# A change to a kernel

A Trainium2 kernel in raw Bass. Each change is traced through the code before it is run; then its result is given, and at the end why.

## The inputs

From the reference program:

~~~python
D_MODEL = 1024
BATCH = 1
SEQ = 1024
DEPTH = 2
DEC_BATCH = 8
DEC_SEQ = 4
PAST_LEN = 4096
PAGE_SIZE = 128
D_HEAD = 64
H_SB = 8
H_DSA = 8
KV_DSA = 2
H_IDX = 8
D_IDX = 64
DSA_TOPK = 256
Q_BLOCK = 128
ROPE_THETA = 10000.0
RK_N = 64
RK_H = D_MODEL // RK_N
RK_DECAY_LORA = 64
RK_AAA_LORA = 64
RK_GATE_LORA = 160
RK_GN_EPS = 64e-5
D_FF = 2816
CONV_W = 3
NORM_EPS = 1e-6
N_ATT_LAYERS = (DEPTH + 1) // 2
N_RWKV_LAYERS = DEPTH // 2
ATT_WIDTH = (H_SB + H_DSA) * D_HEAD
SPLIT_SIZES = (H_SB * D_HEAD, H_SB * D_HEAD, H_SB * D_HEAD,
               H_DSA * D_HEAD, KV_DSA * D_HEAD, KV_DSA * D_HEAD,
               H_IDX * D_IDX, D_IDX, H_IDX)
SPLIT_POINTS = [int(s) for s in np.cumsum(SPLIT_SIZES)[:-1]]
ATT_IN = int(sum(SPLIT_SIZES))
kernel_name = 'sb_dsa_rwkv7_convffn_step'
~~~

The reference program's inputs, by name, type and shape:

~~~text
x_prompt: float32 [1, 1024, 1024]
x_sample: float32 [8, 4, 1024]
cache_sb_k: float32 [1, 320, 128, 8, 64]
cache_sb_v: float32 [1, 320, 128, 8, 64]
cache_dsa_k: float32 [1, 320, 128, 2, 64]
cache_dsa_v: float32 [1, 320, 128, 2, 64]
cache_idx_k: float32 [1, 320, 128, 64]
page_table: int32 [8, 32]
state_wkv: float32 [1, 8, 16, 64, 64]
state_shift: float32 [1, 8, 1024]
state_ffn_conv: float32 [2, 8, 2, 5632]
norm_mix_pre: float32 [2, 1024]
norm_mix_post: float32 [2, 1024]
norm_ffn_pre: float32 [2, 1024]
norm_ffn_post: float32 [2, 1024]
att_w_in: float32 [1, 1024, 2888]
att_w_out: float32 [1, 1024, 1024]
rk_mix: float32 [1, 6, 1024]
rk_w_r: float32 [1, 1024, 1024]
rk_w_k: float32 [1, 1024, 1024]
rk_w_v: float32 [1, 1024, 1024]
rk_w_o: float32 [1, 1024, 1024]
rk_w0: float32 [1, 1024]
rk_w1: float32 [1, 1024, 64]
rk_w2: float32 [1, 64, 1024]
rk_a0: float32 [1, 1024]
rk_a1: float32 [1, 1024, 64]
rk_a2: float32 [1, 64, 1024]
rk_g1: float32 [1, 1024, 160]
rk_g2: float32 [1, 160, 1024]
rk_k_k: float32 [1, 1024]
rk_k_a: float32 [1, 1024]
rk_r_k: float32 [1, 16, 64]
rk_ln_w: float32 [1, 1024]
rk_ln_b: float32 [1, 1024]
ffn_w_up: float32 [2, 1024, 5632]
ffn_conv_w: float32 [2, 3, 5632]
ffn_conv_b: float32 [2, 5632]
ffn_w_down: float32 [2, 2816, 1024]
~~~

## The kernel

This version passes the check below. Parts that the changes do not touch are left out, as marked.

~~~python
from contextlib import ExitStack
import concourse.bass as bass
from concourse import mybir
F32 = mybir.dt.float32
BF16 = mybir.dt.bfloat16
I32 = mybir.dt.int32
ACT = mybir.ActivationFunctionType
ALU = mybir.AluOpType
AX = mybir.AxisListType
P = 128
D = 1024
KD = D // P
SEQ = 1024
NT = SEQ // P
NB, NQ = 8, 4
NS = NB * NQ
T = SEQ + NS
NCH = 3
CW = T // NCH
# ... lines 20 to 22 left out
DH = 64
HP = 4
D_FF = 2816
KF = D_FF // P
EPS = 1e-6
FILL = -1e30
TOPK = 256
LOW = -3e38
OFF_KA, OFF_VA, OFF_QB, OFF_KB, OFF_VB, OFF_QI, OFF_KI, OFF_WI = 512, 1024, 1536, 2048, 2176, 2304, 2816, 2880
class Link:
    def __init__(self, eng, sem):
        self.eng, self.sem, self.base, self.n, self.start = eng, sem, 0, 0, 0
    def __call__(self, ins):
        ins.then_inc(self.sem, 1)
        self.n += 1
        self.eng.wait_ge(self.sem, self.base + self.n)
    def enter(self, i, per):
        self.start = self.base + self.n
        self.base, self.n = i * per + self.start, 0
    def leave(self, times, per):
        assert self.n == per, (self.n, per)
        self.base, self.n = self.start + times * per, 0
class Stage:
    def __init__(self, nc, name):
        self.nc, self.name, self.sems = nc, name, []
# ... lines 48 to 50 left out
    def sb(self, name, shape, dt=F32):
        return self.ctx.enter_context(self.nc.sbuf_tensor(f"{self.name}_{name}", shape, dt))
    def ps(self, name, shape, dt=F32):
        return self.ctx.enter_context(self.nc.psum_tensor(f"{self.name}_{name}", shape, dt))
    def sem(self, name):
        s = self.nc.alloc_semaphore(f"{self.name}_{name}")
        self.sems.append(s)
        return s
# ... lines 59 to 102 left out
        raw = [s.ps(f"raw{i}", [P, KD, P]) for i in range(2)]
        even = [s.ps(f"even{i}", [P, KD, P]) for i in range(2)]
        loaded = [s.sem(f"loaded{t}") for t in range(NT + 1)]
        (gained, tabled, followed, squared, rooted, inverted, normed, turned, even_turned, copied, even_copied) = (s.sem(x) for x in (
            "gained", "tabled", "followed", "squared", "rooted", "inverted", "normed", "turned", "even_turned", "copied", "even_copied"))
# ... lines 108 to 206 left out
def stage_project(nc, K, name, rounds, hT, A, w, done_too=None, junk=None):
    with Stage(nc, name) as s:
        cos, sin, half = K.tables
        acc = [s.ps(f"acc{u}", [P, NCH, 512]) for u in range(2)]
        w_loaded = [s.sem(f"w_loaded{u}") for u in range(2)]
        product, taken, steps = s.sem("product"), s.sem("taken"), s.sem("steps")
# ... lines 213 to 339 left out
    at = sum((t + 1) * P for t in CHOOSING if t < qt)
# ... lines 341 to 344 left out
        kept = [free[:, i * SEQ:(i + 1) * SEQ] for i in range(3)]
        prod = [s.ps(f"prod{i}", [P, 1024]) for i in range(3)]
        product, relued, weighed, turned, laid, followed = (s.sem(x) for x in ("product", "relued", "weighed", "turned", "laid", "followed"))
# ... lines 348 to 408 left out
        self.done = 0
# ... lines 410 to 416 left out
        at = sum((qt + 1) * P for qt in CHOOSING[:t])
# ... lines 418 to 432 left out
        first = 3 + self.n
# ... lines 434 to 436 left out
        bit, at = 30 - (r - first) // self.PER, (r - first) % self.PER
# ... lines 438 to 456 left out
def stage_stick_prompt(nc, K, A, oT):
    steps = [(i, qc, lt) for i in range(HP) for qc in range(2) for lt in range(qc * 4 + 3, -1, -1)]
    M = len(steps)
    R = 3
    first = [m for m in range(M) if steps[m][2] == steps[m][1] * 4 + 3]
# ... lines 462 to 473 left out
        (z_ready, exp_r, capped, ln_r, sp_ready, masked, added, summed, w_ready, w_masked, w_used, o_taken, zeroed) = (s.sem(x) for x in (
            "z_ready", "exp", "capped", "ln", "sp_ready", "masked", "added", "summed", "w_ready", "w_masked", "w_used", "o_taken", "zeroed"))
# ... lines 476 to 621 left out
        (product, masked_r, negated, expd, inverted, scaled, p_turned, p_taken_a, p_taken_v, o_ready, o_taken, laid) = (s.sem(x) for x in (
            "product", "masked", "negated", "expd", "inverted", "scaled", "p_turned", "p_taken_a", "p_taken_v", "o_ready", "o_taken", "laid"))
# ... lines 624 to 634 left out
            def multiply(u):
                qt, p = units[u]
                if u >= 2:
                    pe.wait_ge(masked_r, u - 1)
                h = order(p)
                r, g = h % 4, h // 4
                rows = slice(g * DH, g * DH + DH)
                for a in range(0, width(qt), 512):
                    b = min(a + 512, width(qt))
                    last = pe.matmul(prod[u % 2][:, a:b], A.qb[rows, r, qt * P:(qt + 1) * P], A.kb[rows, 0, a:b], start=True, stop=True)
                last.then_inc(product, 1)
# ... lines 646 to 786 left out
    steps = []
    for half in range(2):
# ... lines 789 to 1057 left out
def stage_index_sample(nc, K, A, I, own):
# ... lines 1059 to 1061 left out
    CH = G * PAGE
    HK = CH // 2
# ... lines 1064 to 1069 left out
        ring = s.sb("ring", [P, NR, G, DH])
# ... lines 1071 to 1078 left out
        acc = [s.ps(f"acc{i}", [P, 512]) for i in range(2)]
        misc = acc[1]
        (built, laid, small, small_taken, steps, turned, copied, product, relued, chunk_done, chunk_taken) = (
            s.sem(x) for x in ("built", "laid", "small", "small_taken", "steps", "turned", "copied", "product",
                               "relued", "chunk_done", "chunk_taken"))
# ... lines 1084 to 1243 left out
def stage_sparse_sample(nc, K, A, I, O, oT):
# ... lines 1245 to 1247 left out
    CH = G * PAGE
# ... lines 1249 to 1254 left out
    with Stage(nc, "ssparse") as s:
# ... lines 1256 to 1266 left out
        acc = [s.ps(f"acc{i}", [P, 512]) for i in range(2)]
# ... lines 1268 to 1314 left out
        def _(pe):
# ... lines 1316 to 1331 left out
            def logits(g):
# ... lines 1333 to 1340 left out
                pe.matmul(acc[g % 2][:, :], bias_rows(half), bias[:, c * CH:(c + 1) * CH], start=False, stop=True,
                          skip_group_check=True).then_inc(x_prod, 1)
# ... lines 1343 to 1361 left out
            def values(half, c):
# ... lines 1363 to 1366 left out
                for u in range(G if c < NC else 1):
                    for b4 in range(4):
                        dst = o[b4 * NS:(b4 + 1) * NS, 0:P]
                        at = u * P + b4 * NS
                        if c == NC:
                            if b4 == 0:
                                pe.wait_ge(new_v, 16)
                            last = pe.matmul(dst, turned_w[0:NQ, n % 2, at:at + NS], vnew[:, half * 4 + b4, :], start=False, stop=True,
                                             skip_group_check=True)
# ... lines 1376 to 1382 left out
                        last = pe.matmul(dst, turned_w[:, n % 2, at:at + NS], vring(v % VR)[:, u, :], start=(c == 0 and u == 0), stop=False,
                                         skip_group_check=True)
# ... lines 1385 to 1456 left out
        def _(dve):
            link = Link(dve, steps)
# ... lines 1459 to 1519 left out
class Lead:
# ... lines 1521 to 1530 left out
            self.mixed = s.sem("mixed")
    def store(self, act):
        if self.keep:
            src, dram, dram_new = self.keep
# ... lines 1535 to 1561 left out
def stage_linear(nc, K, name, src, kt, loads, n, dst, lead=None, first=None, follow=None):
    per = min(n, 2)
    with Stage(nc, name) as s:
        w = [first if u == 0 and first is not None else s.sb(f"w{u}", [P, kt, P]) for u in range(per)]
        acc = [s.ps(f"acc{u}", [P, NCH, 512]) for u in range(per)]
        w_loaded = [s.sem(f"w_loaded{u}") for u in range(per)]
        product, taken, followed = s.sem("product"), s.sem("taken"), s.sem("followed")
# ... lines 1569 to 1573 left out
        def _(sp):
# ... lines 1575 to 1585 left out
            if follow:
# ... lines 1587 to 1589 left out
                sp.wait_ge(followed, 16 * len(follow))
# ... lines 1591 to 1595 left out
        def _(pe):
            lead.turn(pe, K)
            with pe.Fori(0, n // per) as i:
                for u in range(per):
                    pe.wait_ge(w_loaded[u], 16 * n_loads * (i + 1))
# ... lines 1601 to 1607 left out
                    last.then_inc(product, 1)
        @block.vector
        def _(dve):
            dve.sem_inc(taken, per)
            lead.mix(dve)
            lead.copy(dve)
            with dve.Fori(0, n // per) as i:
                for u in range(per):
                    dve.wait_ge(product, per * i + u + 1)
                    out = dst[:, bass.ds(per * i + u, 1), :].rearrange("p o (c n) -> p (o c) n", c=NCH)
                    dve.tensor_copy(out, chunks(acc[u])).then_inc(taken, 1)
def column_loads(w, kt):
    W = w.rearrange("(k p) n -> p k n", p=P)
    return lambda i: [(W[:, :, bass.ds(i * P, P)], slice(0, P), slice(0, kt))]
def attention_out_loads(w):
    W = w[0:HP * P].rearrange("(k p) n -> p k n", p=P)
    S = w[HP * P:].rearrange("(g r d) n -> g d r n", g=2, r=HP)
# ... lines 1625 to 1627 left out
class Taps:
    def __init__(self, conv_w, conv_b, state, taps, stateT):
        self.conv_w, self.conv_b, self.state, self.taps, self.stateT = conv_w, conv_b, state, taps, stateT
# ... lines 1631 to 1638 left out
    def turn(self, pe, K, acc):
        M = 2 * KF
# ... lines 1641 to 1646 left out
    def take(self, dve, acc):
        dve.wait_ge(self.turned, 1)
        dve.tensor_copy(self.taps[:, :, :].rearrange("p j m -> p (j m)"), acc[:, 2, 0:8 * KF])
        dve.tensor_copy(self.stateT.rearrange("p (u m) n -> p u (m n)", u=2), acc[:, 0:2, 0:KF * 16]).then_inc(self.taken, 1)
class Ends:
    def __init__(self, last_u, out_p, out_s, dst):
        self.last_u, self.out_p, self.out_s = last_u, out_p, out_s
        self.rows = dst[:, 2:KD, :].rearrange("p k t -> p (k t)")
    def allocate(self, s):
        self.turned, self.taken, self.stored = s.sem("ends_turned"), s.sem("ends_taken"), s.sem("ends_stored")
    def turn(self, pe, K, acc):
        for g in range(2 * KF // 4):
            if g >= NCH:
                pe.wait_ge(self.taken, g - NCH + 1)
            for m in range(4):
                last = pe.transpose(acc[0:18, g % NCH, m * P:(m + 1) * P], self.last_u[:, g * 4 + m, :], K.ident[:, :])
            last.then_inc(self.turned, 1)
    def take(self, dve, acc):
        for g in range(2 * KF // 4):
            dve.wait_ge(self.turned, g + 1)
            dve.tensor_copy(self.rows[0:18, g * 512:(g + 1) * 512], acc[0:18, g % NCH, :]).then_inc(self.taken, 1)
    def store(self, act):
# ... lines 1669 to 1677 stand in the diff
        acc = [s.ps(f"acc{u}", [P, NCH, 512]) for u in range(2)]
        power = [s.ps(f"power{i}", [P, 512]) for i in range(2)]
        w_loaded = [s.sem(f"w_loaded{u}") for u in range(2)]
        (product, taken, squared, summed, gained, fetched, rooted, inverted, spread, scaled, added, spread_taken, followed) = (s.sem(x) for x in (
            "product", "taken", "squared", "summed", "gained", "fetched", "rooted", "inverted", "spread", "scaled", "added", "spread_taken",
            "followed"))
        n_loads = len(loads(0))
        for part in (taps, ends):
            if part:
                part.allocate(s)
        block = s.block()
        @block.sync
        def _(sp):
            if first is not None:
                sp.sem_inc(w_loaded[0], 16 * n_loads)
            for n in range(KD):
                if n > 0 or first is None:
                    if n >= 2:
                        sp.wait_ge(product, n - 1)
                    for dram, rows, ks in loads(n):
                        sp.dma_start(w[n % 2][rows, ks, :], dram).then_inc(w_loaded[n % 2], 16)
                if n == 1:
                    with nc.allow_non_contiguous_dma(reason="8 KiB of gains, one per partition"):
# ... lines 1701 to 1716 stand in the diff
                pe.matmul(bank[:, :], K.zeros16[:, 0:P], K.zeros16[:, :], start=True, stop=False, skip_group_check=True)
            def sums(i, n):
                pe.wait_ge(squared, KD * i + n + 1)
                for c in range(NCH):
                    last = pe.matmul(power[i][32 * c:32 * c + 32, 0:CW], K.ones[:, 0:32], square[:, n % 2, c * CW:(c + 1) * CW], start=False,
                                     stop=(n == KD - 1), skip_group_check=True)
                last.then_inc(summed, 1)
            def spread_rows(i):
                pe.wait_ge(inverted, i + 1)
                for c in range(NCH):
                    last = pe.matmul(acc[i][:, c, 0:CW], K.ones[32 * c:32 * c + 1, :], inverse[i][32 * c:32 * c + 1, :], start=True, stop=True)
                last.then_inc(spread, 1)
            for n in range(KD):
                pe.wait_ge(w_loaded[n % 2], 16 * n_loads * (n // 2 + 1))
                if n == 1 and ends:
                    ends.turn(pe, K, acc[1])
                    pe.wait_ge(ends.taken, 2 * KF // 4)
                if n >= 2:
# ... lines 1735 to 1741 stand in the diff
                    sums(0, n - 1)
            sums(0, KD - 1)
            pe.wait_ge(taken, KD)
            spread_rows(0)
            if taps:
                taps.turn(pe, K, acc[1])
            if gain_next is not None:
                for k in range(KD):
                    sums(1, k)
                if taps:
                    pe.wait_ge(taps.taken, 1)
                spread_rows(1)
        @block.scalar
        def _(act):
# ... lines 1756 to 1763 left out
            act.activation(inverse[0][0:96, :], power[0][0:96, 0:CW], ACT.Sqrt, bias=K.eps[0:96, 0:1], scale=1.0 / D).then_inc(rooted, 1)
            if gain_next is not None:
                for k in range(KD):
                    act.wait_ge(added, k + 1)
                    act.wait_ge(summed, KD + k - 1)
                    act.activation(square[:, k % 2, :], x_out[:, k, :], ACT.Square).then_inc(squared, 1)
                act.wait_ge(summed, 2 * KD)
                act.activation(inverse[1][0:96, :], power[1][0:96, 0:CW], ACT.Sqrt, bias=K.eps[0:96, 0:1], scale=1.0 / D).then_inc(rooted, 1)
                act.wait_ge(spread, 2)
                act.activation(row3(K.rstd[:, :]), chunks(acc[1]), ACT.Copy).then_inc(spread_taken, 1)
        @block.vector
        def _(dve):
            if ends:
                ends.take(dve, acc[1])
            for n in range(KD):
                dve.wait_ge(product, n + 1)
                if n == 2 and ends:
                    dve.wait_ge(ends.stored, 32)
# ... lines 1782 to 1785 left out
            dve.wait_ge(gained, 16 if gain_next is None else 32)
            if fetch is not None:
                dve.wait_ge(fetched, 16)
            dve.wait_ge(spread, 1)
            def add(k):
                dve.wait_ge(scaled, k + 1)
                dve.tensor_tensor(x_out[:, k, :], x_in[:, k, :], dst[:, k, :], ALU.add).then_inc(added, 1)
            for k in range(KD):
                dve.scalar_tensor_tensor(out=row3(dst[:, k, :]), in0=row3(dst[:, k, :]), scalar=gcol[:, k:k + 1], in1=chunks(acc[0]),
                                         op0=ALU.mult, op1=ALU.mult).then_inc(scaled, 1)
                if k >= 1:
                    add(k - 1)
                if k == 4 and taps:
                    taps.take(dve, acc[1])
            add(KD - 1)
# ... lines 1801 to 1894 stand in the diff
    def __init__(self, nc, c, K, I, O, layer):
        self.nc, self.K, self.I, self.O, self.layer = nc, K, I, O, layer
        self.stack = c.enter_context(ExitStack())
        tensor = self.stack.enter_context
# ... lines 1899 to 1904 stand in the diff
    def follow(self):
        return [(self.w_up[:, :, :], up_first(self.I.ffn_w_up[self.layer]))]
    def run(self, x, h, gain_next):
        nc, K, I, O, layer = self.nc, self.K, self.I, self.O, self.layer
# ... lines 1909 to 1920 stand in the diff
        rows = s.sb("rows", [P, 2, D])
        tp = [s.ps(f"tp{i}", [P, KD, P]) for i in range(2)]
        turned, taken = s.sem("turned"), s.sem("taken")
        stored = [s.sem(f"stored{i}") for i in range(2)]
        block = s.block()
        @block.tensor
        def _(pe):
            for t in range(NT + 1):
                n = P if t < NT else NS
# ... lines 1930 to 1953 left out
CHUNK = 64
# ... lines 1955 to 1961 left out
def stage_rwkv_vectors(nc, K, I, x, h, xx, V, E, B, prev, O, follow):
    n_vec = len(VECTORS)
    with Stage(nc, "vec") as s:
# ... lines 1965 to 1967 left out
        ends = s.sb("ends", [P, KD, 1 + NB])
# ... lines 1969 to 1972 left out
        made, spread, followed, scaled, shifted = (s.sem(n) for n in ("made", "spread", "followed", "scaled", "shifted"))
        loaded, turned, taken, picked, stored = (s.sem(x) for x in ("loaded", "turned", "taken", "picked", "stored"))
        block = s.block()
        src = [I.rk_mix[0][j] for j in range(6)] + [x[0] for x in (I.rk_w0, I.rk_a0, I.rk_k_k, I.rk_k_a)]
# ... lines 1977 to 1985 left out
        def _(sp):
# ... lines 1987 to 1989 left out
            for dst_w, dram in follow:
                sp.dma_start(dst_w, dram).then_inc(followed, 16)
# ... lines 1992 to 1995 left out
            sp.dma_start(O.shift_p[0], last_row[0:1, :]).then_inc(stored, 16)
            sp.dma_start(O.shift_s[0], last_row[1:1 + NB, :]).then_inc(stored, 16)
            sp.wait_ge(stored, 32)
            sp.wait_ge(spread, 16 * (NCH - 1))
# ... lines 2000 to 2041 left out
def stage_lora(nc, K, name, m, w1, second, rank, inner, bias, outer, dst, lead, follow=()):
    parts = [(a, min(P, rank - a)) for a in range(0, rank, P)]
    with Stage(nc, name) as s:
        w2 = s.sb("w2", [P, len(parts), D])
        t = [K.rstd if i == 0 else s.sb(f"t{i}", [P, T]) for i in range(len(parts))]
        acc = [s.ps(f"acc{i}", [P, NCH, 512]) for i in range(2)]
        loaded, product, taken, followed = s.sem("loaded"), s.sem("product"), s.sem("taken"), s.sem("followed")
# ... lines 2049 to 2098 left out
def sums_of_heads(pe, E, bank, k, src):
    for c in range(NCH):
        last = pe.matmul(bank[32 * c:32 * c + 16, 0:CW], E[:, k, :], src[:, c * CW:(c + 1) * CW], start=False, stop=(k == KD - 1),
                         skip_group_check=True)
# ... lines 2103 to 2105 left out
        last = pe.matmul(bank3[:, c, 0:CW], B[32 * c:32 * c + 16, k, :], rows[32 * c:32 * c + 16, :], start=True, stop=True)
    return last
def stage_keys(nc, K, V, E, B, k_, a_, kk, bb, kf, S):
    VK, VA = VECTORS.index("k_k"), VECTORS.index("k_a")
    with Stage(nc, "keys") as s:
# ... lines 2111 to 2115 left out
        (squared, summed, rooted, steps, kf_half, kk_made, bb_made, spread_made, turned, row_taken, stored_row) = (s.sem(x) for x in (
            "squared", "summed", "rooted", "steps", "kf_half", "kk_made", "bb_made", "spread_made", "turned", "row_taken",
            "stored_row"))
# ... lines 2119 to 2172 left out
        def _(dve):
            link = Link(dve, steps)
# ... lines 2175 to 2198 left out
def stage_recurrence(nc, K, I, S, O, yrow, y, scratch):
    H = 16
    C2 = 2 * CHUNK
    with Stage(nc, "scan") as s:
        rate, bb, kf, v, L, minus = (s.sb(x, [P, KD, P]) for x in ("rate", "bb", "kf", "v", "L", "exp_minus"))
        AR = s.sb("AR", [P, 3, KD, P])
# ... lines 2205 to 2218 left out
        U = s.ps("u", [P, 8, 512])
        names = ("r", "rate", "kk", "bb", "kf", "v")
        QR = DH // 4
        new = {n: spare[:, 4 * D + i * NQ * DH:4 * D + (i + 1) * NQ * DH].rearrange("p (q j) -> p q j", q=NQ) for i, n in enumerate(names)}
# ... lines 2223 to 2632 left out
        def _(dve):
# ... lines 2634 to 2662 left out
            def take_big(t, q):
# ... lines 2664 to 2667 left out
                for a in range(2):
                    bank = U[:, 4 + q % 2 * 2 + a, :].rearrange("p (k j x n) -> p k j x n", k=2, j=2, x=2)
# ... lines 2670 to 2693 left out
            def take_transitions(t):
                for n in range(2):
                    dve.wait_ge(g_made, 2 * t + n + 1)
                    ks = slice(4 * n, 4 * n + 4)
                    for c in range(2):
                        bank = U[:, 6 - 2 * n + c, :].rearrange("p (k x n) -> p k x n", k=4, x=2)
# ... lines 2700 to 2745 left out
            done = 0
            for t in range(NT + 1):
# ... lines 2748 to 2752 left out
                done = some(done, sample_share(t, 0))
                for l in range(1, NLV):
# ... lines 2755 to 2770 left out
                    done = some(done, sample_share(t, l))
# ... lines 2772 to 2774 left out
def stage_rwkv_out(nc, K, S, V, E, B, yrow, r, kf, y, follow):
    VR, VW, VB = (VECTORS.index(x) for x in ("r_k", "ln_w", "ln_b"))
    with Stage(nc, "gn") as s:
# ... lines 2778 to 2782 left out
        rstd, bonus = s.sb("rstd", [P, CW]), s.sb("bonus", [P, CW])
# ... lines 2784 to 2848 left out
        def _(act):
# ... lines 2850 to 2859 left out
            act.activation(bonus[0:96, :], dot[0:96, 0:CW], ACT.Copy).then_inc(bonus_taken, 1)
        @block.vector
        def _(dve):
# ... lines 2863 to 2866 left out
            dve.tensor_copy(y[:, :, SEQ:T], mid[1][:, 0, 0:KD * NS].rearrange("p (k n) -> p k n", k=KD)).then_inc(row_taken, 1)
# ... lines 2868 to 2873 left out
            dve.reciprocal(rstd[0:96, :], rstd[0:96, :]).then_inc(inverted, 1)
            def scale(k):
                dve.wait_ge(rstd_spread, k + 1)
                dve.wait_ge(moved, KD)
                dve.scalar_tensor_tensor(out=row3(y[:, k, :]), in0=row3(y[:, k, :]), scalar=V[:, VW, k:k + 1], in1=chunks(mid[0]),
                                         op0=ALU.mult, op1=ALU.mult).then_inc(scaled, 1)
# ... lines 2880 to 2884 left out
            def shift(k):
                dve.wait_ge(scaled, k + 1)
                dve.wait_ge(weighed, k + 1)
                dve.scalar_tensor_tensor(out=y[:, k, :], in0=y[:, k, :], scalar=V[:, VB, k:k + 1], in1=v[:, k, :],
                                         op0=ALU.add, op1=ALU.add).then_inc(shifted, 1)
            def gate(k):
# ... lines 2891 to 2899 left out
def rwkv(nc, K, I, O, x, h, F):
    S = Names()
    S.r, S.rate, S.kk, S.bb, S.kf, S.v, S.g, S.x = (
        nc.dram_tensor(f"s_{n}", (P, KD, T), F32).ap() for n in ("r", "rate", "kk", "bb", "kf", "v", "g", "x"))
    S.new = {n: nc.dram_tensor(f"s_{n}_new", (NS, D), F32).ap() for n in ("r", "rate", "kk", "bb", "kf", "v")}
    yrow = nc.dram_tensor("s_y_new", (NS, D), F32).ap()
    with ExitStack() as outer:
# ... lines 2907 to 2909 left out
        with ExitStack() as c:
# ... lines 2911 to 2913 left out
            def first(w):
# ... lines 2915 to 2919 left out
            m, z = (c.enter_context(nc.sbuf_tensor(n, [P, KD, T], F32)) for n in ("mixed", "projected"))
# ... lines 2921 to 2928 left out
            stage_lora(nc, K, "lg", m, lg1, I.rk_g2[0], 160, ACT.Sigmoid, None, ACT.Copy, x,
                       lead(5, (z, S.rate, S.new["rate"]), idle))
            stage_lora(nc, K, "la", m, la1, I.rk_a2[0], 64, ACT.Copy, V[:, VECTORS.index("a0"), :], ACT.Sigmoid, z,
                       lead(4, (x, S.g, None)), first(I.rk_w_k[0]))
            stage_linear(nc, K, "rk", m, KD, column_loads(I.rk_w_k[0], KD), KD, xx, lead(2), w0)
            stage_keys(nc, K, V, E, B, xx, z, h, m, x, S)
        stage_recurrence(nc, K, I, S, O, yrow, h, x)
        with ExitStack() as c:
            with ExitStack() as c2:
                r = c2.enter_context(nc.sbuf_tensor("receptance", [P, KD, T], F32))
# ... lines 2939 to 2945 stand in the diff
    ctx = ExitStack()
    def sb(c, name, shape, dt=F32):
        return c.enter_context(nc.sbuf_tensor(name, shape, dt))
    with ctx:
        K.ones, K.ident = sb(ctx, "ones", [P, P]), sb(ctx, "ident", [P, P])
        K.eps = sb(ctx, "eps", [P, 1])
        K.zeros16 = sb(ctx, "zeros16", [P, 512], BF16)
        K.x_save = nc.dram_tensor("x_save", (P, KD, T), F32).ap()
        K.saved = nc.alloc_semaphore("x_saved")
        oT = sb(ctx, "oT", [P, KD, T])
        with ExitStack() as att:
# ... lines 2957 to 2972 left out
            with ExitStack() as c:
                A.va, A.vb, A.wi = sb(c, "va", [P, HP, T]), sb(c, "vb", [P, 1, T]), sb(c, "wi", [8, T])
                with ExitStack() as c2:
                    hT = sb(c2, "hT", [P, KD, T])
                    W = I.att_w_in[0].rearrange("(k p) n -> p k n", p=P)
                    index, others = input_rounds(W, A)
                    free = oT[:, :, :].rearrange("p k t -> p (k t)")
# ... lines 2980 to 2992 left out
            K.step_keys_in = [nc.alloc_semaphore(f"step_keys_in{i}") for i in range(STEP_PAGES)]
            K.unit_keys_in = [nc.alloc_semaphore(f"unit_keys_in{i}") for i in range(UNITS_AHEAD)]
            own = A.scores[:, 0:STEP_PAGES // 2 * 512].rearrange("p (i n) -> p i n", n=512)
            stage_index_sample(nc, K, A, I, own)
            stage_stick_sample(nc, K, A, I, O, oT, own)
            stage_sparse_sample(nc, K, A, I, O, oT)
        h = sb(ctx, "h", [P, KD, T])
        K.rstd, K.gain = sb(ctx, "rstd", [P, T]), sb(ctx, "gain", [P, KD])
        x = oT
        with ExitStack() as c:
# ... lines 3003 to 3009 stand in the diff
            rwkv(nc, K, I, O, x, h, F)
            F.run(x, h, None)
        stage_y(nc, K, "y", x, O.y_prompt, O.y_sample)
NAMES = ['x_prompt', 'x_sample', 'cache_sb_k', 'cache_sb_v', 'cache_dsa_k', 'cache_dsa_v', 'cache_idx_k', 'page_table',
         'state_wkv', 'state_shift', 'state_ffn_conv', 'norm_mix_pre', 'norm_mix_post', 'norm_ffn_pre', 'norm_ffn_post',
         'att_w_in', 'att_w_out', 'rk_mix', 'rk_w_r', 'rk_w_k', 'rk_w_v', 'rk_w_o', 'rk_w0', 'rk_w1', 'rk_w2',
         'rk_a0', 'rk_a1', 'rk_a2', 'rk_g1', 'rk_g2', 'rk_k_k', 'rk_k_a', 'rk_r_k', 'rk_ln_w', 'rk_ln_b',
         'ffn_w_up', 'ffn_conv_w', 'ffn_conv_b', 'ffn_w_down']
OUTS = [('y_prompt', (1, SEQ, D)), ('y_sample', (NB, NQ, D)),
# ... lines 3019 to 3023 left out
def kernel(x_prompt, x_sample, cache_sb_k, cache_sb_v, cache_dsa_k, cache_dsa_v, cache_idx_k, page_table,
# ... lines 3025 to 3047 left out
    I, O, K = Names(), Names(), Names()
# ... lines 3049 to 3052 left out
     I.rk_r_k, I.rk_ln_w, I.rk_ln_b, I.ffn_w_up, I.ffn_conv_w, I.ffn_conv_b, I.ffn_w_down) = (aps[n] for n in NAMES)
    (O.y_prompt, O.y_sample, O.sb_k_p, O.sb_k_s, O.sb_v_p, O.sb_v_s, O.dsa_k_p, O.dsa_k_s, O.dsa_v_p,
     O.dsa_v_s, O.idx_k_p, O.idx_k_s, O.wkv_p, O.wkv_s, O.shift_p, O.shift_s, O.ffn_conv_p, O.ffn_conv_s) = (outs[n] for n, _ in OUTS)
    K.cos, K.sin = aps["rope_cos"], aps["rope_sin"]
# ... lines 3057 to 3059 left out
~~~

## The check

Each version is built for the chip and then run in the instruction-level simulator with its race detector on. The run must end, and the outputs must be finite and agree with the reference within bounds. A version can fail by a data race, a semaphore race, a deadlock, NaN or inf, wrong values, a read of memory that it has not written, or a refusal by the build. The simulator fills memory that was never written with NaN and refuses most reads of bytes that still belong to an earlier tile.

## Change 1, to the kernel above

~~~diff
--- before.py
+++ after.py
@@ -1669,9 +1669,10 @@
         act.wait_ge(self.taken, 2 * KF // 4)
         act.dma_start(self.out_p.rearrange("b w n -> (b w) n"), self.rows[0:2, 0:2 * D_FF]).then_inc(self.stored, 16)
         act.dma_start(self.out_s.rearrange("b w n -> (b w) n"), self.rows[2:18, 0:2 * D_FF]).then_inc(self.stored, 16)
-def stage_out(nc, K, name, src, kt, loads, dst, x_in, x_out, gain, gain_next, fetch=None, first=None, taps=None, ends=None, follow=()):
+def stage_out(nc, K, name, src, kt, loads, dst, x_in, x_out, gain, gain_next, fetch=None, first=None, taps=None, ends=None, follow=(), save=None, lent=False):
     with Stage(nc, name) as s:
-        w = [first if u == 0 and first is not None else s.sb(f"w{u}", [P, kt, P]) for u in range(2)]
+        w = [first if u == 0 and first is not None and not lent else s.sb(f"w{u}", [P, kt, P]) for u in range(2)]
+        w_first = first if lent else w[0]
         square = s.sb("square", [P, 2, T])
         inverse = [s.sb(f"inverse{i}", [P, CW]) for i in range(2)]
         gcol = s.sb("gcol", [P, KD])
@@ -1701,16 +1702,20 @@
                         sp.dma_start(gcol[:, :], gain.rearrange("(k p) -> p k", p=P)).then_inc(gained, 16)
                         if gain_next is not None:
                             sp.dma_start(K.gain[:, :], gain_next.rearrange("(k p) -> p k", p=P)).then_inc(gained, 16)
-                    if fetch is not None:
-                        sp.dma_start(x_in[:, :, :], fetch).then_inc(fetched, 16)
                     if taps:
                         taps.load(sp)
+                if n == 2 and fetch is not None:
+                    sp.dma_start(x_in[:, :, :], fetch).then_inc(fetched, 16)
             if follow:
                 sp.wait_ge(product, KD - 1)
                 for dst_w, dram in follow:
                     sp.dma_start(dst_w, dram).then_inc(followed, 16)
                 sp.wait_ge(followed, 16 * len(follow))
             sp.wait_ge(gained, 16 if gain_next is None else 32)
+            if save is not None:
+                for k in range(KD):
+                    sp.wait_ge(added, k + 1)
+                    sp.dma_start(save[0][:, k, :], x_out[:, k, :]).then_inc(save[1], 16)
         @block.tensor
         def _(pe):
             for bank in power:
@@ -1735,7 +1740,7 @@
                     pe.wait_ge(taken, n - 1)
                 for c in range(NCH):
                     for k in range(kt):
-                        last = pe.matmul(acc[n % 2][:, c, 0:CW], w[n % 2][:, k, :], src[:, k, c * CW:(c + 1) * CW],
+                        last = pe.matmul(acc[n % 2][:, c, 0:CW], (w[n % 2] if n else w_first)[:, k, :], src[:, k, c * CW:(c + 1) * CW],
                                          start=(k == 0), stop=(k == kt - 1))
                 last.then_inc(product, 1)
                 if n >= 1:
@@ -1801,94 +1806,233 @@
             if gain_next is not None:
                 dve.wait_ge(rooted, 2)
                 dve.reciprocal(inverse[1][0:96, :], inverse[1][0:96, :]).then_inc(inverted, 1)
-def stage_ffn_up(nc, K, name, w_up, x, hT, taps, stateT, last_u, hidden, first, follow):
+GROUPS = 4
+GP, GS = SEQ // GROUPS, NS // GROUPS
+GW = GP + GS
+HALF = 2 * GW
+HK = KD // 2
+PRODUCTS = 7
+def stage_ffn_up(nc, K, name, w_up, x, saved, hT, taps, stateT, last_u, hidden, first, follow):
     W = w_up.rearrange("(k p) n -> p k n", p=P)
     UW = 2 + SEQ + NB * 6
     CO = UW - 2
     S0 = 2 + SEQ
-    SP2 = SEQ - 2 * CW
+    PAIRS = KF // 2
     with Stage(nc, name) as s:
-        w = [first, s.sb("w1", [P, KD, P])]
+        raw = [[first if (par, u) == (0, 0) else s.sb(f"w{par}{u}", [P, KD, P]) for u in range(2)] for par in range(2)]
         ubuf = [s.sb(f"u{u}", [P, UW]) for u in range(2)]
         cbuf = [s.sb(f"c{u}", [P, UW]) for u in range(2)]
-        acc = [s.ps(f"acc{u}", [P, NCH, 512]) for u in range(2)]
-        w_loaded = [s.sem(f"w_loaded{u}") for u in range(2)]
-        product, evacuated, conved, gelued, steps, zeroed, scaled, followed = (s.sem(x) for x in (
-            "product", "evacuated", "conved", "gelued", "steps", "zeroed", "scaled", "followed"))
+        free = x[:, :, :].rearrange("p k t -> p (k t)")
+        t1, t2, t4 = (free[:, i * HK * HALF:(i + 1) * HK * HALF].rearrange("p (k n) -> p k n", k=HK) for i in range(3))
+        mixes = free[:, 3 * HK * HALF:3 * HK * HALF + 4 * HK * P].rearrange("p (i k n) -> p i k n", i=4, k=HK)
+        s1, s2, s3, s4 = (mixes[:, i] for i in range(4))
+        p1 = K.rstd[:, 0:HALF].rearrange("p (g n) -> p g n", g=2)
+        u2 = K.rstd[:, HALF:2 * HALF].rearrange("p (g n) -> p g n", g=2)
+        u3 = s.sb("u3", [P, 2, GW])
+        lower, upper = slice(0, HK), slice(HK, KD)
+        b11, t3, b21, b22 = hT[:, lower, 0:HALF], hT[:, lower, HALF:T], hT[:, upper, 0:HALF], hT[:, upper, HALF:T]
+        acc = {n: s.ps(f"acc_{n}", [P, 2, 512]) for n in "abcd"}
+        w_loaded = [[s.sem(f"w_loaded{par}{u}") for u in range(2)] for par in range(2)]
+        product, copied, first_done, evac, mixed, tmade, conved, gelued, kept, steps, zeroed, scaled, followed = (s.sem(n) for n in (
+            "product", "copied", "first_done", "evac", "mixed", "tmade", "conved", "gelued", "kept", "steps", "zeroed", "scaled", "followed"))
+        s.sems.append(saved)
         block = s.block()
-        def per_seq(ap, a, b):
+        def done(j, n):
+            return PRODUCTS * j + n + 1
+        def ev(j, n):
+            return 8 * j + n + 1
+        def seqs(ap, a, b):
             return ap.rearrange("p (b t) -> p b t", b=NB)[:, :, a:b]
+        def prompt_cols(u, half):
+            return ubuf[u][:, 2 + half * 2 * GP:2 + (half + 1) * 2 * GP].rearrange("p (g n) -> p g n", g=2)
+        def sample_cols(u, half):
+            four = ubuf[u][:, S0:UW].rearrange("p (b t) -> p b t", b=NB)[:, 4 * half:4 * half + 4, 2:6]
+            return four.rearrange("p (g b) t -> p g b t", g=2)
+        def main(t):
+            return t[:, :, 0:GP]
+        def tail(t):
+            return t[:, :, GP:GW].rearrange("p g (b t) -> p g b t", t=NQ)
+        def bank(n):
+            return acc[n][:, :, 0:GW]
         @block.sync
         def _(sp):
-            sp.sem_inc(w_loaded[0], 16)
-            sp.dma_start(w[1][:, :, :], W[:, :, D_FF:D_FF + P]).then_inc(w_loaded[1], 16)
-            with sp.Fori(0, KF - 1) as j:
-                for u in range(2):
-                    sp.wait_ge(product, 2 * j + u + 1)
-                    sp.dma_start(w[u][:, :, :], W[:, :, bass.ds(j * P + u * D_FF + P, P)]).then_inc(w_loaded[u], 16)
+            sp.sem_inc(w_loaded[0][0], 16)
+            sp.dma_start(raw[0][1][:, :, :], W[:, :, D_FF:D_FF + P]).then_inc(w_loaded[0][1], 16)
+            for u in range(2):
+                sp.dma_start(raw[1][u][:, :, :], W[:, :, u * D_FF + P:u * D_FF + 2 * P]).then_inc(w_loaded[1][u], 16)
+            with sp.Fori(0, PAIRS - 1) as i:
+                for par in range(2):
+                    j = 2 * i + par
+                    sp.wait_ge(product, done(j, 6))
+                    sp.wait_ge(mixed, 4 * j + 4)
+                    for u in range(2):
+                        sp.dma_start(raw[par][u][:, :, :], W[:, :, bass.ds(j * P + 2 * P + u * D_FF, P)]).then_inc(w_loaded[par][u], 16)
+            sp.wait_ge(product, done(KF - 1, 3))
             for dst_w, dram in follow:
                 sp.dma_start(dst_w, dram).then_inc(followed, 16)
             sp.wait_ge(followed, 16 * len(follow))
         @block.tensor
         def _(pe):
-            with pe.Fori(0, KF) as j:
-                for u in range(2):
-                    pe.wait_ge(w_loaded[u], 16 * (j + 1))
-                    pe.wait_ge(evacuated, 2 * j + u + 1)
-                    for c in range(NCH):
-                        for k in range(KD):
-                            if u == 0:
-                                pe.wait_ge(scaled, c * KD + k + 1)
-                            last = pe.matmul(acc[u][:, c, 0:CW], w[u][:, k, :], hT[:, k, c * CW:(c + 1) * CW],
-                                             start=(k == 0), stop=(k == KD - 1))
-                    last.then_inc(product, 1)
+            pe.sem_inc(product, 1)
+            def multiply(n, weights, moving, begin):
+                for g in range(2):
+                    for k in range(HK):
+                        last = pe.matmul(acc[n][:, g, 0:GW], weights[:, k, :], moving[:, k, g * GW:(g + 1) * GW], start=begin and k == 0,
+                                         stop=k == HK - 1, skip_group_check=True)
+                last.then_inc(product, 1)
+            with pe.Fori(0, PAIRS) as i:
+                for par in range(2):
+                    j = 2 * i + par
+                    gate, value = raw[par]
+                    pe.wait_ge(w_loaded[par][0], 16 * (i + 1))
+                    pe.wait_ge(first_done, j + 1)
+                    pe.wait_ge(scaled, 3 * HK)
+                    multiply("a", gate[:, lower, :], b11, True)
+                    pe.wait_ge(mixed, 4 * j + 1)
+                    pe.wait_ge(tmade, 1)
+                    pe.wait_ge(evac, ev(j, 0))
+                    multiply("d", s1, t1, True)
+                    pe.wait_ge(mixed, 4 * j + 2)
+                    pe.wait_ge(tmade, 3)
+                    multiply("b", s2, t2, True)
+                    pe.wait_ge(mixed, 4 * j + 3)
+                    multiply("c", s3, t3, True)
+                    pe.wait_ge(copied, j + 1)
+                    multiply("a", gate[:, upper, :], b21, False)
+                    pe.wait_ge(tmade, 4)
+                    pe.wait_ge(evac, ev(j, 2))
+                    multiply("c", value[:, upper, :], t4, False)
+                    pe.wait_ge(mixed, 4 * j + 4)
+                    pe.wait_ge(evac, ev(j, 4))
+                    multiply("d", s4, b22, False)
         @block.scalar
         def _(act):
             act.wait_ge(zeroed, 2)
-            act.sem_inc(evacuated, 2)
+            act.sem_inc(first_done, 1)
+            act.sem_inc(kept, 1)
             with act.Fori(0, KF) as j:
+                act.wait_ge(product, done(j, 1))
+                act.wait_ge(evac, ev(j, 0))
+                act.wait_ge(tmade, 4)
+                act.activation(p1, bank("a"), ACT.Copy).then_inc(copied, 1)
                 for u in range(2):
                     m = bass.ds(j + u * KF, 1)
-                    act.wait_ge(product, 2 * j + u + 1)
-                    act.wait_ge(conved, 2 * j + u + 1)
-                    act.activation(ubuf[u][:, 2:2 + 2 * CW].rearrange("p (c n) -> p c n", c=2), acc[u][:, 0:2, 0:CW], ACT.Copy)
-                    act.activation(ubuf[u][:, 2 + 2 * CW:S0], acc[u][:, 2, 0:SP2], ACT.Copy)
-                    new = acc[u][:, 2, SP2:CW]
-                    act.activation(per_seq(ubuf[u][:, S0:UW], 2, 6), new.rearrange("p (b t) -> p b t", b=NB), ACT.Copy)
-                    act.activation(per_seq(ubuf[u][:, S0:UW], 0, 2), stateT[:, m, :].rearrange("p o (b t) -> p (o b) t", b=NB), ACT.Copy)
-                    act.activation(last_u[:, m, 0:2], acc[u][:, 2, SP2 - 2:SP2].rearrange("p (o t) -> p o t", o=1), ACT.Copy)
-                    act.activation(last_u[:, m, 2:18].rearrange("p o (b t) -> p (o b) t", b=NB), per_seq(new, 2, 4), ACT.Copy)\
-                       .then_inc(evacuated, 1)
+                    act.activation(seqs(ubuf[u][:, S0:UW], 0, 2), stateT[:, m, :].rearrange("p o (b t) -> p (o b) t", b=NB), ACT.Copy)
+                act.wait_ge(product, done(j, 5))
+                act.activation(prompt_cols(0, 0), main(bank("a")), ACT.Copy)
+                act.activation(sample_cols(0, 0), tail(bank("a")), ACT.Copy).then_inc(first_done, 1)
                 act.wait_ge(conved, 2 * j + 3)
                 act.activation(cbuf[0][:, 0:CO], cbuf[0][:, 0:CO], ACT.Gelu_apprx_tanh).then_inc(gelued, 1)
+                for u in range(2):
+                    m = bass.ds(j + u * KF, 1)
+                    act.activation(last_u[:, m, 0:2], ubuf[u][:, S0 - 2:S0].rearrange("p (o t) -> p o t", o=1), ACT.Copy)
+                    ins = act.activation(last_u[:, m, 2:18].rearrange("p o (b t) -> p (o b) t", b=NB), seqs(ubuf[u][:, S0:UW], 4, 6), ACT.Copy)
+                ins.then_inc(kept, 1)
         @block.vector
         def _(dve):
-            for c in range(NCH):
-                at = slice(c * CW, (c + 1) * CW)
-                for k in range(KD):
-                    dve.scalar_tensor_tensor(out=hT[:, k, at], in0=x[:, k, at], scalar=K.gain[:, k:k + 1], in1=K.rstd[:, at],
-                                             op0=ALU.mult, op1=ALU.mult).then_inc(scaled, 1)
+            link = Link(dve, steps)
+            def scale_half(k, half):
+                at = slice(half * 2 * GP, (half + 1) * 2 * GP)
+                out = hT[:, k, half * HALF:(half + 1) * HALF].rearrange("p (g n) -> p g n", g=2)[:, :, 0:GP]
+                dve.scalar_tensor_tensor(out=out, in0=x[:, k, at].rearrange("p (g n) -> p g n", g=2), scalar=K.gain[:, k:k + 1],
+                                         in1=K.rstd[:, at].rearrange("p (g n) -> p g n", g=2), op0=ALU.mult, op1=ALU.mult).then_inc(scaled, 1)
+            def scale_samples(k):
+                out = hT[:, k, :].rearrange("p (g n) -> p g n", g=GROUPS)[:, :, GP:GW]
+                dve.scalar_tensor_tensor(out=out, in0=x[:, k, SEQ:T].rearrange("p (g n) -> p g n", g=GROUPS), scalar=K.gain[:, k:k + 1],
+                                         in1=K.rstd[:, SEQ:T].rearrange("p (g n) -> p g n", g=GROUPS), op0=ALU.mult, op1=ALU.mult)\
+                   .then_inc(scaled, 1)
+            def mix_weights(par, i, j):
+                gate, value = raw[par]
+                if i == 0:
+                    dve.tensor_tensor(s1, value[:, lower, :], value[:, upper, :], ALU.add).then_inc(mixed, 1)
+                    dve.wait_ge(mixed, 4 * j + 1)
+                elif i == 1:
+                    dve.tensor_tensor(s2, s1, gate[:, lower, :], ALU.subtract).then_inc(mixed, 1)
+                elif i == 2:
+                    dve.tensor_tensor(s3, value[:, lower, :], gate[:, lower, :], ALU.subtract).then_inc(mixed, 1)
+                else:
+                    dve.tensor_tensor(s4, gate[:, upper, :], s2, ALU.subtract).then_inc(mixed, 1)
+            for k in range(HK):
+                scale_half(k, 0)
+                scale_samples(k)
+            for k in range(HK):
+                scale_half(k, 1)
+            for k in range(HK, KD):
+                scale_half(k, 0)
+                scale_half(k, 1)
+                scale_samples(k)
+            dve.wait_ge(scaled, 3 * KD)
+            dve.wait_ge(saved, 16 * KD)
+            dve.tensor_tensor(t1, t3, b11, ALU.subtract).then_inc(tmade, 1)
+            for u in range(2):
+                dve.wait_ge(w_loaded[0][u], 16)
+            mix_weights(0, 0, 0)
+            dve.wait_ge(tmade, 1)
+            dve.tensor_tensor(t3, t3, b22, ALU.subtract).then_inc(tmade, 1)
+            mix_weights(0, 1, 0)
+            dve.wait_ge(tmade, 2)
+            dve.tensor_tensor(t2, b11, t3, ALU.subtract).then_inc(tmade, 1)
+            mix_weights(0, 2, 0)
+            dve.wait_ge(tmade, 3)
+            dve.tensor_tensor(t4, b21, t2, ALU.subtract).then_inc(tmade, 1)
             for u in range(2):
                 dve.memset(ubuf[u][:, 0:2], 0.0).then_inc(zeroed, 1)
-            dve.sem_inc(conved, 2)
-            link = Link(dve, steps)
-            with dve.Fori(0, KF) as j:
-                link.enter(j, 8)
-                for u in range(2):
-                    m = bass.ds(j + u * KF, 1)
-                    tap = [taps[:, i, m] for i in range(4)]
-                    dve.wait_ge(evacuated, 2 * j + u + 3)
-                    c = cbuf[u][:, 0:CO]
-                    link(dve.tensor_scalar(c, ubuf[u][:, 0:CO], tap[0], tap[3], ALU.mult, ALU.add))
-                    link(dve.scalar_tensor_tensor(out=c, in0=ubuf[u][:, 1:1 + CO], scalar=tap[1], in1=c, op0=ALU.mult, op1=ALU.add))
-                    link(dve.scalar_tensor_tensor(out=c, in0=ubuf[u][:, 2:2 + CO], scalar=tap[2], in1=c, op0=ALU.mult, op1=ALU.add))
-                    dve.sem_inc(conved, 1)
+            dve.sem_inc(conved, 1)
+            dve.sem_inc(evac, 1)
+            def convolve(u, j):
+                m = bass.ds(j + u * KF, 1)
+                tap = [taps[:, i, m] for i in range(4)]
+                c = cbuf[u][:, 0:CO]
+                link(dve.tensor_scalar(c, ubuf[u][:, 0:CO], tap[0], tap[3], ALU.mult, ALU.add))
+                link(dve.scalar_tensor_tensor(out=c, in0=ubuf[u][:, 1:1 + CO], scalar=tap[1], in1=c, op0=ALU.mult, op1=ALU.add))
+                link(dve.scalar_tensor_tensor(out=c, in0=ubuf[u][:, 2:2 + CO], scalar=tap[2], in1=c, op0=ALU.mult, op1=ALU.add))
+                dve.sem_inc(conved, 1)
+            def one_pair(i, par, last):
+                j = 2 * i + par
+                dve.wait_ge(product, done(j, 0))
+                dve.wait_ge(mixed, 4 * j + 3)
+                mix_weights(par, 3, j)
+                dve.wait_ge(copied, j + 1)
+                dve.wait_ge(product, done(j, 3))
+                dve.wait_ge(evac, ev(j, 0))
+                dve.tensor_tensor(u2, p1, bank("b"), ALU.add).then_inc(evac, 1)
+                dve.wait_ge(product, done(j, 4))
+                dve.wait_ge(evac, ev(j, 1))
+                dve.tensor_tensor(u3[:, :, :], u2, bank("c"), ALU.add).then_inc(evac, 1)
+                dve.wait_ge(evac, ev(j, 2))
+                dve.wait_ge(kept, j + 1)
+                dve.tensor_tensor(prompt_cols(1, 1), main(u3), main(bank("d")), ALU.add).then_inc(evac, 1)
+                dve.tensor_tensor(sample_cols(1, 1), tail(u3), tail(bank("d")), ALU.add).then_inc(evac, 1)
+                if not last:
+                    after = i if par == 0 else i + 1
+                    for u in range(2):
+                        dve.wait_ge(w_loaded[1 - par][u], 16 * (after + 1))
+                    dve.wait_ge(mixed, 4 * j + 4)
+                    for q in range(3):
+                        mix_weights(1 - par, q, j + 1)
+                dve.wait_ge(product, done(j, 6))
+                dve.tensor_tensor(prompt_cols(1, 0), main(u2), main(bank("c")), ALU.add).then_inc(evac, 1)
+                dve.tensor_tensor(sample_cols(1, 0), tail(u2), tail(bank("c")), ALU.add).then_inc(evac, 1)
+                dve.wait_ge(evac, ev(j, 6))
+                dve.wait_ge(first_done, j + 2)
+                convolve(1, j)
+                dve.wait_ge(product, done(j, 7))
+                dve.tensor_tensor(prompt_cols(0, 1), main(u2), main(bank("d")), ALU.add).then_inc(evac, 1)
+                dve.tensor_tensor(sample_cols(0, 1), tail(u2), tail(bank("d")), ALU.add).then_inc(evac, 1)
+                dve.wait_ge(evac, ev(j, 8))
+                convolve(0, j)
                 dve.wait_ge(gelued, j + 1)
                 out = hidden[:, bass.ds(j, 1), :].rearrange("p o t -> p (o t)")
                 link(dve.tensor_tensor(out[:, 0:SEQ], cbuf[0][:, 0:SEQ], cbuf[1][:, 0:SEQ], ALU.mult))
-                link(dve.tensor_tensor(out[:, SEQ:T].rearrange("p (b t) -> p b t", b=NB), per_seq(cbuf[0][:, S0:UW], 0, 4),
-                                       per_seq(cbuf[1][:, S0:UW], 0, 4), ALU.mult))
-            link.leave(KF, 8)
+                link(dve.tensor_tensor(out[:, SEQ:T].rearrange("p (b t) -> p b t", b=NB), seqs(cbuf[0][:, S0:UW], 0, 4),
+                                       seqs(cbuf[1][:, S0:UW], 0, 4), ALU.mult))
+            with dve.Fori(0, PAIRS - 1) as i:
+                link.enter(i, 16)
+                for par in range(2):
+                    one_pair(i, par, False)
+            link.leave(PAIRS - 1, 16)
+            for par in range(2):
+                one_pair(PAIRS - 1, par, par == 1)
 def up_first(w_up):
     return w_up.rearrange("(k p) n -> p k n", p=P)[:, :, 0:P]
 class Ffn:
@@ -1899,6 +2043,9 @@
         self.taps = tensor(nc.sbuf_tensor(f"taps{layer}", [P, 4, 2 * KF], F32))
         self.stateT = tensor(nc.sbuf_tensor(f"stateT{layer}", [P, 2 * KF, 16], F32))
         self.w_up = tensor(nc.sbuf_tensor(f"w_up_first{layer}", [P, KD, P], F32))
+        self.x_save = nc.dram_tensor(f"x_between{layer}", (P, KD, T), F32).ap()
+        self.saved = nc.alloc_semaphore(f"x_between_saved{layer}")
+        self.keep_x = (self.x_save, self.saved)
     def prepare(self):
         I, layer = self.I, self.layer
         return Taps(I.ffn_conv_w[layer], I.ffn_conv_b[layer], I.state_ffn_conv[layer], self.taps, self.stateT[:, :, :])
@@ -1909,12 +2056,12 @@
         with ExitStack() as c:
             hidden = c.enter_context(nc.sbuf_tensor(f"hidden{layer}", [P, KF, T], F32))
             last_u = c.enter_context(nc.sbuf_tensor(f"last_u{layer}", [P, 2 * KF, 18], F32))
-            w_down = c.enter_context(nc.sbuf_tensor(f"w_down_first{layer}", [P, KF, P], F32))
+            w_down = x[:, :, :].rearrange("p k t -> p (k t)")[:, 0:KF * P].rearrange("p (k n) -> p k n", k=KF)
             first_down = I.ffn_w_down[layer].rearrange("(k p) n -> p k n", p=P)[:, :, 0:P]
-            stage_ffn_up(nc, K, f"fup{layer}", I.ffn_w_up[layer], x, h, self.taps, self.stateT, last_u, hidden, self.w_up,
+            stage_ffn_up(nc, K, f"fup{layer}", I.ffn_w_up[layer], x, self.saved, h, self.taps, self.stateT, last_u, hidden, self.w_up,
                          [(w_down[:, :, :], first_down)])
             stage_out(nc, K, f"fdown{layer}", hidden, KF, column_loads(I.ffn_w_down[layer], KF), h, x, x, I.norm_ffn_post[layer], gain_next,
-                      first=w_down, ends=Ends(last_u, O.ffn_conv_p[layer], O.ffn_conv_s[layer], h))
+                      fetch=self.x_save, first=w_down, lent=True, ends=Ends(last_u, O.ffn_conv_p[layer], O.ffn_conv_s[layer], h))
         self.stack.close()
 def stage_y(nc, K, name, x, out_p, out_s):
     with Stage(nc, name) as s:
@@ -2939,7 +3086,7 @@
                 stage_rwkv_out(nc, K, S, V, E, B, yrow, r, x, h, [(F.w_up[:, :, :], I.rk_w_o[0].rearrange("(k p) n -> p k n", p=P)[:, :, 0:P])])
             z = c.enter_context(nc.sbuf_tensor("mixer_out", [P, KD, T], F32))
             stage_out(nc, K, "ro", h, KD, column_loads(I.rk_w_o[0], KD), z, x, x, I.norm_mix_post[1], I.norm_ffn_pre[1], fetch=S.x, first=F.w_up,
-                      taps=F.prepare(), follow=F.follow())
+                      taps=F.prepare(), follow=F.follow(), save=F.keep_x)
 class Names:
     pass
 def build(nc, I, O, K):
@@ -3003,7 +3150,7 @@
             F = Ffn(nc, c, K, I, O, 0)
             with nc.sbuf_tensor("x_again", [P, KD, T], F32) as x_again:
                 stage_out(nc, K, "aout", oT, KD, attention_out_loads(I.att_w_out[0]), h, x_again, x, I.norm_mix_post[0], I.norm_ffn_pre[0],
-                          fetch=K.x_save, taps=F.prepare(), follow=F.follow())
+                          fetch=K.x_save, taps=F.prepare(), follow=F.follow(), save=F.keep_x)
             F.run(x, h, I.norm_mix_pre[1])
         with ExitStack() as c:
             F = Ffn(nc, c, K, I, O, 1)
~~~

### Trace

1. Hunks in order.
 - `stage_out`: gains `save` and `lent`; `w_first` for product 0; the `fetch` DMA moves from n==1 to n==2; SP stores `x_out` row by row on `save[1]`.
 - `stage_ffn_up`: rewritten as seven half-size products. PSUM `acc` a–d (two banks each); SBUF `raw`, `u3`; t1, t2, t4 and s1–s4 inside `x`; t3 inside `hT`; p1 and u2 inside `K.rstd`. New counters are `product`, `copied`, `first_done`, `evac`, `mixed`, `tmade`, `conved`, `kept`.
 - `Ffn`: DRAM `x_between`, semaphore `saved`; `w_down` becomes a view of `x`.
 - Callers: `save=F.keep_x` twice, `fetch=self.x_save`, `lent=True` for fdown.

2. Algebra. Let A11, A12 be gate lower/upper, A21, A22 value lower/upper, and B the halves of hT. s1=A21+A22, s2=s1−A11, s3=A21−A11, s4=A12−s2. t1=B12−B11, t3=B12−B22, t2=B11−t3=B22−t1, t4=B21−t2. Both s3 and t3 carry a flipped sign, so their product is right.
 - Bank a: A11·B11, then +A12·B21, which is gate half 0.
 - u2=A11·B11+s2·t2, u3=u2+s3·t3.
 - Value half 1 = u3+s1·t1. Bank c then adds A22·t4, and u2+c is value half 0. Bank d then adds s4·B22, and u2+d is gate half 1.
 These are the Winograd identities with the signs matching.

3. Layout. GP=256, GS=8, GW=264, HALF=528, T=1056. The t's take 3·4·528=6336 elements of `free` and the mixes 4·4·128=2048, total 8384 of 8448. p1 and u2 fill 2·528=1056 of `K.rstd`. PSUM takes 4·2=8 banks, exactly all; each output column range is 264 ≤ 512. Prompt columns 2..514 and 514..1026 tile ubuf; each sample group is two sequences of four, which agrees between `scale_samples`, `tail` and `sample_cols`. The latter has three free dimensions with steps 12, 6 and 1, and no later dimension changes partition.

4. SBUF. ffn_up adds two more raw buffers (8192 B) and u3 (2112 B), and loses w_down (22·128·4=11264 B): 960 B less. In fdown, the stage's own w0 replaces the external w_down at equal size.

5. Is product 0 in fdown reading live bytes? SP in ffn_up does `sp.wait_ge(product, done(KF - 1, 3))`, 7·21+4=151: initial 1, 147 earlier products, then a, d, b of the last tile. Those d and b are the last readers of t1 and t2. w_down covers elements 0..2815, inside t1 (0..2111) and t2 (2112..4223), so t4 and the mixes are untouched. SP waits for `followed` before ending. In fdown, n==0 loads nothing and increments `w_loaded[0]`; at n==2 SP has waited product ≥ 1, so product 0 is finished before `fetch` overwrites x. DVE waits `fetched` before adding.

6. Who holds the residual meanwhile? `save` waits `added` k+1 before each row. DVE waits `saved` 16·KD=128 before its first write to x. Eight DMAs share the semaphore, and the Trainium skill's DMA page warns that partial counts say nothing about which bytes landed; only the full total is waited for here. `s.sems.append(saved)` puts clearing on the stage's omitted lines; the printed waits all come before that stage ends.

7. Scaling. DVE issues 8 + 4 + 12 = 24 `scaled` increments. PE's 3·HK=12 covers lower halves and samples, so B11 is complete. DVE waits 24 before t1. t3 overwrites B12 only after tmade 1, t2 after 2, t4 after 3. PE waits tmade 1 for t1, 3 for t2 (and hence t3), 4 for t4. PE's B21 and B22 readers have waited tmade ≥3. ACT waits tmade 4 before p1 overwrites rstd, and DVE's u2 follows it, so no scaling read remains.

8. Could a PSUM bank be overwritten before its read? Per tile evac is u2, u3, two for (1,1), two for (1,0), two for (0,1): eight, matching `ev`.
 - j=0: PE starts a with first_done 1, d with evac 1; b and c follow in order.
 - Second a waits copied 1; second c waits ev(0,2)=3, after u3; second d waits ev(0,4)=5, after both reads of d.
 - j=10: d waits 81=1+80, which includes the last reads of b, c, d for j=9. a waits first_done 11, ACT's last read of a.
 - j=21: same form, 169 and 22.
 DVE and ACT wait product before each bank read. A `start=False` product meets bits set by the tile's own first product on the same columns, so it adds.

9. Weight mixing. s4 for j waits done(j,0), so the previous s4 product is complete, and mixed 4j+3. s1–s3 for j+1 come after done(j,4) (a, d, b, c read) and mixed 4j+4, which protects s2. SP reloads raw after done(j,6), past the last raw read by PE, and mixed 4j+4, past DVE's. SP loops ten times over two parities, loading tiles 2..21; each semaphore ends at 176. At i=9, par 1, DVE asks for raw[0] at 16·11, which is reached. The final pair skips mixing only at j=21.

10. ubuf and cbuf. conved starts at 1 and gains two per tile; ACT waits 2j+3, after both convolutions, so ACT's next state and gate writes cannot overtake a convolution read. DVE waits kept j+1 before writing ubuf, protecting the last_u reads. It waits first_done j+2, which orders ACT's state copies and gate half 0, and ev(j,6) or ev(j,8) for its own columns. ACT's last_u reads pass through conved, so its own earlier ubuf writes are ordered too. ACT's later overwrite of gate half 0 follows its reads through `copied`, which PE waits before the second a, and ACT's own wait for done(j,5), and disjoint state columns need nothing. Link count is 2·(3+3+2)=16 per trip, as passed to enter and leave.

11. Does any cycle close? For j=1, DVE waits raw[0] for tile 2; SP needs done(0,6)=7 and mixed 4, both reached within tile 0. ACT's p1 copy needs only PE's first product, which needs ACT's prior first_done; gelu needs DVE's convolutions, which need first_done already given. No wait points forward in tile order. Sequencer increments that seed counters precede the engine's counted instructions.

12. Operand legality: every added DVE add has at most one PSUM input, the others start at partition 0, and ACT writes SBUF. The fp32 regrouping costs a few roundings only.

13. Forecast: no fault stands. The riskiest new access is w_down loaded over t1 and t2 while tile 21 is running, closed by `sp.wait_ge(product, done(KF - 1, 3))`, with fdown's n==2 wait closing the later overwrite. Remaining doubt lies in omitted stage lines that clear `saved`.

Verdict before the run: it passes the check (chance of passing: 83 in 100).

### Result

The version passed the check. It also gave the right result on a Trainium2 chip.

## Why change 1 passed

A near version failed with a data race:

~~~text
RaceCondition: Single-core race (core 0)
WRITE(oT) without proper synchronization with prior op WRITE(oT) that updates fdown0_w_loaded0 to 32, but this WRITE only waited on fdown0_w_loaded0 >= 16 since its last clear or decrement (378 increments before that are not counted). Both are SDMA packets (numbered per (queue, engine) ring, over the whole run, in the order their producers registered them): prior is packets on HWDGE queue of SP (qSPDynamicHW) engines 0,1,2,3,4,5,6,7,8,9,10,11,12,13,14,15 (#1040 on engine 0); current is packets on HWDGE queue of SP (qSPDynamicHW) engines 0,1,2,3,4,5,6,7,8,9,10,11,12,13,14,15 (#1041 on engine 0) [cut]
[cut]
~~~

From that version to this one (the hunks that bear on the fault; one other is left out):

~~~diff
--- before.py
+++ after.py
@@ -1670,7 +1670,8 @@
         act.dma_start(self.out_p.rearrange("b w n -> (b w) n"), self.rows[0:2, 0:2 * D_FF]).then_inc(self.stored, 16)
         act.dma_start(self.out_s.rearrange("b w n -> (b w) n"), self.rows[2:18, 0:2 * D_FF]).then_inc(self.stored, 16)
-def stage_out(nc, K, name, src, kt, loads, dst, x_in, x_out, gain, gain_next, fetch=None, first=None, taps=None, ends=None, follow=(), save=None):
+def stage_out(nc, K, name, src, kt, loads, dst, x_in, x_out, gain, gain_next, fetch=None, first=None, taps=None, ends=None, follow=(), save=None, lent=False):
     with Stage(nc, name) as s:
-        w = [first if u == 0 and first is not None else s.sb(f"w{u}", [P, kt, P]) for u in range(2)]
+        w = [first if u == 0 and first is not None and not lent else s.sb(f"w{u}", [P, kt, P]) for u in range(2)]
+        w_first = first if lent else w[0]
         square = s.sb("square", [P, 2, T])
         inverse = [s.sb(f"inverse{i}", [P, CW]) for i in range(2)]
@@ -1740,5 +1741,5 @@
                 for c in range(NCH):
                     for k in range(kt):
-                        last = pe.matmul(acc[n % 2][:, c, 0:CW], w[n % 2][:, k, :], src[:, k, c * CW:(c + 1) * CW],
+                        last = pe.matmul(acc[n % 2][:, c, 0:CW], (w[n % 2] if n else w_first)[:, k, :], src[:, k, c * CW:(c + 1) * CW],
                                          start=(k == 0), stop=(k == kt - 1))
                 last.then_inc(product, 1)
@@ -2061,5 +2062,5 @@
                          [(w_down[:, :, :], first_down)])
             stage_out(nc, K, f"fdown{layer}", hidden, KF, column_loads(I.ffn_w_down[layer], KF), h, x, x, I.norm_ffn_post[layer], gain_next,
-                      fetch=self.x_save, first=w_down, ends=Ends(last_u, O.ffn_conv_p[layer], O.ffn_conv_s[layer], h))
+                      fetch=self.x_save, first=w_down, lent=True, ends=Ends(last_u, O.ffn_conv_p[layer], O.ffn_conv_s[layer], h))
         self.stack.close()
 def stage_y(nc, K, name, x, out_p, out_s):
~~~

The easiest place to break is oT in fdown. `w_down` is now a view of `x`, which is oT, and SP both loads weight tiles and fetches the residual into `x_in`. In the near version `w[0]` was `first`, so the n==2 load of `w[0]` wrote oT. The next SP instruction, `sp.dma_start(x_in[:, :, :], fetch)`, then wrote all of oT with no wait between. The message ties the prior WRITE(oT) to `fdown0_w_loaded0` reaching 32: a seed of 16 plus that one load. The message names only oT and consecutive packets #1040 and #1041, but the current write must be the fetch: the only other later SP writes to oT, the loads from n==4 on, wait product 3 or more, behind PE's own wait for `fdown0_w_loaded0` at 32, while this write had waited only on 16. The deciding rule is the DMA skill page's: a DMA's write is not ordered behind an earlier DMA's write on the same queue; a completion wait between them orders them.

This version has `first is not None and not lent`, so `w[0]` is the stage's own buffer, and `w_first` keeps the view for product 0 alone. The remaining conflict, product 0 reading the view against the fetch, is closed by `sp.wait_ge(product, n - 1)` at n==2. The load of the view itself waits `done(KF - 1, 3)` and is complete before fup ends. Later loads into the lent slot (n==4, 6) would also have written over the fetched residual; not run.

The trace in hindsight. The forecast was right. Steps 4 and 5 decided it: step 4 gives fdown its own w0, and step 5 shows product 0 finished before the fetch. Neither step sets the n==2 weight load against the fetch, the exact pair the near version raced on, and step 13 credits only the waits. Step 11 is false twice. "needs only PE's first product": ACT also waits `evac` ev(j, 0) and `tmade` 4. "No wait points forward in tile order": DVE in tile j waits for tile j+1's weights, whose load depends on tile j-1, so no cycle forms. Step 1 is loose too: it lists `product` and `conved` as new counters, but the old `stage_ffn_up` already had both names, and only their counting changes. The other counts recompute (151, 128, 81, 169, 176, -960 B). Steps 6 and 13 rested on left-out clearing of `saved`; the simulator pass and the right chip result settle that doubt for these runs.

To carry over. When a weight slot is lent from a buffer that a later DMA refills, check every load that reuses that slot, not just its first read: two writes on one DMA queue need a completion wait between them or separate buffers.
